# A change to a kernel

A Trainium2 kernel in Tile. Each change is traced through the code before it is run; then its result is given, and at the end why.

## The inputs

From the reference program:

~~~python
D_MODEL = 1024
BATCH = 1
SEQ = 256
DEPTH = 2
GRID_W = 64
CTX_LEN = 256
N_EVEN = (DEPTH + 1) // 2
N_ODD = DEPTH // 2
HEAD_DIM = 64
ATTN_HEADS = (D_MODEL // 2) // HEAD_DIM
ATTN_KV_HEADS = ATTN_HEADS // 4
ATTN_GROUP = ATTN_HEADS // ATTN_KV_HEADS
WINDOW = 128
ATTN_BLOCK = 128
ROPE_BASE = 10000.0
HGRN_EXPAND = 128
HGRN_WIDTH = D_MODEL // 2
HGRN_HEADS = HGRN_WIDTH // HGRN_EXPAND
HGRN_DK = HGRN_EXPAND
HGRN_DV = HGRN_EXPAND
CHUNK = 64
RET_HEADS = 4
RET_DK = D_MODEL // RET_HEADS
RET_DV = 2 * RET_DK
RET_BASE = 10000.0
FFN_HIDDEN = -(-8 * D_MODEL // (3 * 256)) * 256
A_Q = ATTN_HEADS * HEAD_DIM
A_KV = ATTN_KV_HEADS * HEAD_DIM
EVEN_PARTS = (('a_q', A_Q), ('a_k', A_KV), ('a_v', A_KV), ('b_q', HGRN_WIDTH), ('b_ff', HGRN_WIDTH),
              ('b_fb', HGRN_WIDTH), ('b_i', HGRN_WIDTH), ('b_g', HGRN_WIDTH))
EVEN_IN = A_Q + 2 * A_KV + 5 * HGRN_WIDTH
EVEN_OUT = A_Q + HGRN_HEADS * HGRN_DV
ODD_OUT = RET_HEADS * RET_DV
EPS = 1e-6
DN_HEADS = 8
def setup_inputs(seed=0):
    out = dict(first_inputs(seed))
    for name, value in second_inputs(seed + 1).items():
        if name != "x":
            out[name + "_2"] = value
    return out
def setup_inputs(seed=0):
    import zlib
    import numpy as np
    out = dict(_drawn_inputs(seed))
    spreads = {}
    factors = {'norm_g': 4.031,
     'attn_qk_norm_g': 8.0,
     'attn_sink': 8.0,
     'hgrn_out_norm_g': 8.0,
     'hgrn_lb': 8.0,
     'norm_mix_2': 4.818,
     'dn_norm_2': 7.643,
     'swa_q_norm_2': 8.0,
     'swa_k_norm_2': 8.0,
     'swa_sinks_2': 3.885,
     'norm_ffn_2': 3.041,
     'ffn_conv_b_2': 5.245}
    for name, (base, spread) in spreads.items():
        noise = np.random.default_rng([zlib.crc32(name.encode()), seed]).standard_normal(out[name].shape)
        drawn = base * np.exp(spread * noise) if base else spread * noise
        out[name] = jnp.asarray(drawn.astype(out[name].dtype))
    for name, factor in factors.items():
        out[name] = (out[name] * factor).astype(out[name].dtype)
    return out
~~~

## The kernel

This version passes the check below. Parts that the changes do not touch are left out, as marked.

~~~python
from contextlib import ExitStack, contextmanager
import numpy as np
import concourse.bass as bass
import concourse.tile as tile
from concourse import mybir
from concourse.ap import AP
from concourse._compat import with_exitstack
F32 = mybir.dt.float32
F32R = mybir.dt.float32r
I32 = mybir.dt.int32
AF = mybir.ActivationFunctionType
ALU = mybir.AluOpType
AX = mybir.AxisListType
PSUM = bass.MemoryType.PSUM
P = 128
D = 1024
NEG = -1.0e30
EPS = 1e-6
FFH = 2816
NFB = FFH // P
def _consts():
    c = {}
# ... lines 23 to 38 left out
    c["rmask"] = f(np.tile((np.arange(512) % 64 != 0)[None], (P, 1)))
# ... lines 40 to 43 left out
    for tb in range(2):
# ... lines 45 to 48 left out
    c["pinv"] = np.tile(pinv[None], (P, 1))
    groups = {"even": [k for k in c if k in ("rmask",) or k[:4] in ("acos", "asin")],
              "lev": [k for k in c if k.startswith("lev")]}
    groups["main"] = [k for k in c if not any(k in g for g in groups.values())]
    cols, arrs = {}, {}
    for g, names in groups.items():
        off = 0
        for k in names:
            cols[k] = (off, off + c[k].shape[1])
            off += c[k].shape[1]
        arrs[g] = np.ascontiguousarray(np.concatenate([c[k] for k in names], 1).astype(np.float32))
# ... lines 60 to 77 left out
_COLS, _ARRS = _consts()
def _rev(ap):
    dims = [list(d) for d in ap.ap]
    s, n = dims[-1]
    dims[-1] = [-s, n]
    return AP(ap.tensor, ap.offset + s * (n - 1), dims)
class Net:
    def __init__(self, ctx, tc, I, out):
        self.ctx, self.tc, self.nc, self.I, self.out = ctx, tc, tc.nc, I, out
        self.n = 0
        e = ctx.enter_context
        self.cp = e(tc.tile_pool(name="cp", bufs=1, reuse_waits="tile"))
        self.wp = e(tc.tile_pool(name="wp", bufs=2))
        self.st = e(tc.tile_pool(name="st", bufs=4))
        self.mpool = e(tc.tile_pool(name="mp", bufs=1, reuse_waits="tile"))
        self.gran, self.pool_every = 0, 4
    def t(self, pool, shape, dtype=F32, tag=None, bufs=None):
        self.n += 1
        kw = {} if bufs is None else {"bufs": bufs}
        return pool.tile(list(shape), dtype, tag=tag or f"u{self.n}", name=f"{tag or 'u'}_{self.n}", **kw)
    @contextmanager
    def psum(self, **banks):
        assert sum(banks.values()) == 8
        self.n += 1
        self.banks = banks
        with self.tc.tile_pool(name=f"ps{self.n}", bufs=1, space=PSUM, reuse_waits="tile") as self.ps:
            for tag in ("acc", "mod", "rc", "sm"):
                if tag in banks:
                    self.bank(tag)
            yield
    def bank(self, tag):
        if tag not in self.banks:
            tag = "acc" if tag == "mod" else "sm"
        return self.t(self.ps, [P, 512], tag=tag, bufs=self.banks[tag])
    def acc(self):
        return self.bank("acc")
    def sm(self):
        return self.bank("sm")
    def rc(self):
        return self.bank("rc")
    def sw(self):
        return self.bank("mod")
    def col(self, w=1, tag="col"):
        return self.t(self.st, [P, w], tag=f"{tag}{w}", bufs=8 if w == 1 else 3)
    def const(self, pool, group):
        a = _ARRS[group]
        ct = self.t(pool, a.shape, I32 if a.dtype == np.int32 else F32, tag=f"k_{group}", bufs=1)
        self.nc.sync.dma_start(ct, self.I[f"k_{group}"])
        return ct
    def c(self, name, group=None):
        a, b = _COLS[name]
        return (self.cmain if group is None else group)[:, a:b]
    def rsqrt(self, ss, w, scale):
        v = self.col(w, "rv")
        self.nc.gpsimd.tensor_scalar(v, ss, scale, EPS, ALU.mult, ALU.add)
        r = self.col(w, "rr")
        self.nc.gpsimd.tensor_tensor(r, v, self.neghalf[:, 0:w], ALU.pow)
        return r
    def split(self, hi, lo, src, lo_eng=None):
        self.nc.scalar.copy(hi, src)
        (lo_eng or self.nc.vector).tensor_tensor(lo, src, hi.bitcast(F32), ALU.subtract)
# ... lines 139 to 141 left out
        raw = v(self.t(self.wp, [P, 1024], tag="raw", bufs=4))
# ... lines 143 to 151 left out
    def mm3(self, out, ah, al, bh, bl, start, stop):
        mm = self.nc.tensor.matmul
        mm(out, lhsT=ah, rhs=bh, start=start, stop=False)
        mm(out, lhsT=ah, rhs=bl, start=False, stop=False)
        mm(out, lhsT=al, rhs=bh, start=False, stop=stop)
    def proj_tm(self, h, tbs, w, c0, cw, evac, rows=None, kbs=None, tail=0):
        kbs = list(range(w.shape[0] // P)) if kbs is None else list(kbs)
        per = min(len(kbs), 1024 // cw)
        outer = tail * per >= len(kbs)
        accs = {} if outer else {tb: self.acc() for tb in tbs}
        k0s = list(range(0, len(kbs), per))
        def load(k0):
            ks = kbs[k0:k0 + per]
            if rows is not None:
                srcs = rows(ks, c0, cw)
            else:
                s = w[ks[0] * P:(ks[-1] + 1) * P, c0:c0 + cw].rearrange("(k p) n -> p k n", p=P)
                srcs = [(0, P, 0, len(ks), s)]
            wh, wl = self.wload(srcs, len(ks), cw)
            return [(k, wh[:, j, :], wl[:, j, :]) for j, k in enumerate(ks)]
        def mul(tb, n, k, wh, wl):
            hh, hl = h(k)
            s = slice(n * P, n * P + P)
            self.mm3(accs[tb][:, :cw], hh[:, s], hl[:, s], wh, wl, k == kbs[0], k == kbs[-1])
        cut = len(k0s) - tail
        for k0 in k0s[:cut]:
            for kw in load(k0):
                for n, tb in enumerate(tbs):
                    mul(tb, n, *kw)
        last = [kw for k0 in k0s[cut:] for kw in load(k0)]
        for n, tb in enumerate(tbs):
            if outer:
                accs[tb] = self.acc()
            for kw in last:
                mul(tb, n, *kw)
            evac(tb, accs[tb][:, :cw])
    def proj_narrow(self, h, tbs, w, c0, cw, evac):
        for o in range(0, cw, 256):
            self.proj_tm(h, tbs, w, c0 + o, 256, lambda tb, pa, s=slice(o, o + 256): evac(tb, s, pa), tail=2)
    def wfm(self, w, c0):
        g = []
        for k0 in (0, 4):
            s = w[k0 * P:(k0 + 4) * P, c0:c0 + 256].rearrange("(k p) n -> p k n", p=P)
            g.append(self.wload([(0, P, 0, 4, s)], 4, 256))
        return lambda k: (g[k // 4][0][:, k % 4], g[k // 4][1][:, k % 4])
    def fm_block(self, h, t0, t1, wt, fb, out):
        s = slice(fb * P, fb * P + P)
        mm = self.nc.tensor.matmul
        for k in range(8):
            wh, wl = wt(k)
            hh, hl = h(k)
            mm(out, lhsT=wh[:, s], rhs=hh[:, t0:t1], start=k == 0, stop=False)
            mm(out, lhsT=wh[:, s], rhs=hl[:, t0:t1], start=False, stop=False)
            mm(out, lhsT=wl[:, s], rhs=hh[:, t0:t1], start=False, stop=k == 7)
    def fm_pair(self, h, T, w, c0):
        wt = self.wfm(w, c0)
        for f0 in range(0, 2, 512 // T):
            pa = self.acc().rearrange("p (f t) -> p f t", t=T)
            for f in range(512 // T):
                self.fm_block(h, 0, T, wt, f0 + f, pa[:, f])
            yield slice(f0, f0 + 512 // T), pa
    def setup(self):
        nc, I = self.nc, self.I
        self.cmain = self.const(self.cp, "main")
        self.ident = self.c("ident")
        self.neghalf = self.t(self.cp, [P, 40], tag="neghalf")
        nc.gpsimd.memset(self.neghalf, -0.5)
        self.half = self.t(self.cp, [P, 16], tag="half")
        nc.gpsimd.memset(self.half, 0.5)
        self.ones2 = self.t(self.cp, [P, 2], tag="ones2")
        nc.gpsimd.memset(self.ones2, 1.0)
        rows = self.t(self.wp, [P, 1024], tag="raw", bufs=4)[:96, :P]
        r8 = lambda a: a.rearrange("(k p) -> k p", p=P)
        self.vidx = {}
        at = 0
        def put(key, ap):
            nonlocal at
            n = ap.shape[0]
            nc.sync.dma_start(rows[at:at + n], ap)
            self.vidx[key] = at
            at += n
        put("c", I["c"].rearrange("o (k p) -> (o k) p", p=P))
        put("cc", r8(I["c_ctx"]))
        put("c2", I["c_2"].rearrange("o (k p) -> (o k) p", p=P))
        put("ng", I["norm_g"].rearrange("l s (k p) -> (l s k) p", p=P))
        put("nm", I["norm_mix_2"].rearrange("l (k p) -> (l k) p", p=P))
        put("nf", I["norm_ffn_2"].rearrange("l (k p) -> (l k) p", p=P))
        put("lb", I["hgrn_lb"].rearrange("l (k p) -> (l k) p", p=P))
        pt = self.sm()
        nc.tensor.transpose(pt[:, :at], rows[:at], self.ident[:at, :at])
        self.vc = self.t(self.cp, [P, 96], tag="vcols")
        nc.vector.tensor_copy(self.vc[:, :at], pt[:, :at])
        self.ones = self.t(self.cp, [P, 32], tag="ones")
        nc.gpsimd.memset(self.ones, 1.0)
        sil = self.sil = self.t(self.cp, [P, 24], tag="sil")
        nc.scalar.activation(sil, self.vc[:, 0:24], AF.Silu)
        self.cond = []
        for keys in ((0, 8), (16,)):
            s = self.t(self.cp, [P, 8, 32], tag=f"cond{len(self.cond)}")
            nc.gpsimd.memset(s, 0.0)
            for m, o in enumerate(keys):
                nc.vector.tensor_copy(s[:, :, m], sil[:, o:o + 8])
            self.cond.append(s)
    def vcol(self, key, i, n=8):
        a = self.vidx[key] + i * n
        return self.vc[:, a:a + n]
    def mods(self, w, bias, cond, nm):
        self.n += 1
        cols = self.t(self.mpool, [P, 2, 48], tag="modcols", bufs=4)
        dram = self.tc.dram_tile([nm, 6 * D], F32, name=f"moddram{self.n}")
        return {"w": w, "bias": bias, "cond": cond, "nm": nm, "cols": cols, "dram": dram}
    def mod_round(self, M, r, big=False):
        nc = self.nc
        w, cond = M["w"], M["cond"]
        pa = self.bank("mod")
        gw = 2 if big else 1
        for k in range(8):
            for g in range(0, 4, gw):
                raw = self.t(self.wp, [P, 1024], tag="raw", bufs=4) if big else self.t(self.mpool, [P, 512], tag="mraw", bufs=3)
                c0 = r * 2048 + g * 512
                nc.sync.dma_start(raw, w[k * P:k * P + P, c0:c0 + gw * 512])
                for q in range(gw):
                    nc.tensor.matmul(pa[32 * (g + q):32 * (g + q) + 32], lhsT=cond[:, k, :], rhs=raw[:, q * 512:q * 512 + 512],
                                     start=k == 0, stop=k == 7)
        self.mod_cols(M, r, pa, range(M["nm"]))
    def mod_sums(self, M, r, pool, v):
        nc = self.nc
        pa = self.bank("mod")
        for g in range(4):
            acc = self.t(pool, [P, 512], tag="macc", bufs=2)
            for k in range(8):
                raw = self.t(self.mpool, [P, 512], tag="mraw", bufs=3)
                c0 = r * 2048 + g * 512
                nc.sync.dma_start(raw, M["w"][k * P:k * P + P, c0:c0 + 512])
                if k:
                    nc.vector.scalar_tensor_tensor(acc, raw, v[:, k:k + 1], acc, ALU.mult, ALU.add)
                else:
                    nc.scalar.activation(acc, raw, AF.Copy, scale=v[:, 0:1])
            nc.tensor.matmul(pa[32 * g:32 * g + 32], lhsT=self.ones, rhs=acc, start=True, stop=True)
        self.mod_cols(M, r, pa, range(1))
    def mod_cols(self, M, r, pa, ms):
        nc = self.nc
        bias, cols, dram = M["bias"], M["cols"], M["dram"]
        row = self.t(self.mpool, [P, 512], tag="modrow", bufs=1)
        nc.gpsimd.memset(row, 0.0)
        for m in ms:
            src = bias[r * 2048:r * 2048 + 2048].rearrange("(g n) -> g n", n=512)
            nc.sync.dma_start(self.quads(row, m), src)
        nc.vector.tensor_tensor(row, pa, row, ALU.add)
        if r > 0:
            for m in ms:
                nc.sync.dma_start(dram[m, r * 2048:r * 2048 + 2048].rearrange("(g n) -> g n", n=512), self.quads(row, m))
        pt = self.bank("mod")
        for j in range(4):
            nc.tensor.transpose(pt[:, j * P:j * P + P], row[:, j * P:j * P + P], self.ident)
        v = pt.rearrange("p (j g q) -> p g j q", j=4, q=32)
        for m in ms:
            nc.vector.tensor_copy(cols[:, m, r * 16:r * 16 + 16].rearrange("p (g j) -> p g j", g=4), v[:, :, :, m])
    def quads(self, row, m):
        return row.rearrange("(g q) n -> g q n", q=32)[:, m]
    def modpair(self, cols, m, shift, scale, gain):
        a = self.t(self.mpool, [P, 8], tag="moda", bufs=4)
        self.nc.vector.scalar_tensor_tensor(a, cols[:, m, scale * 8:scale * 8 + 8], 1.0, gain, ALU.add, ALU.mult)
        return a, cols[:, m, shift * 8:shift * 8 + 8]
    def gate(self, pool, dram, m, sec, bufs=1):
        gt = self.t(pool, [P, D], tag="gate", bufs=bufs)
        self.nc.sync.dma_start(gt, dram[m, sec * D:sec * D + D].unsqueeze(0).to_broadcast([P, D]))
        return gt
    def square(self, x, pool, bufs=2):
        junk = self.t(pool, [P, x.shape[-1]], tag="xs", bufs=bufs)
        ss = self.col()
        self.nc.scalar.activation(junk, x, AF.Square, scale=float(D ** -0.5), accum_out=ss)
        return ss
    def norm_fm_rows(self, x, pool, bank="sm", part=EPS):
        nc = self.nc
        if isinstance(x, tuple):
            src, x = x[0], self.t(pool, [P, D], tag="xin", bufs=4)
            nc.sync.dma_start(x, src)
        ss = self.square(x if part is EPS else x[:, 512:], pool)
        rs = self.col(1, "rs")
        nc.gpsimd.tensor_scalar(ss, ss, part, None, ALU.add)
        nc.gpsimd.tensor_tensor(rs, ss, self.neghalf[:, 0:1], ALU.pow)
        diag = self.t(pool, [P, P], tag="diag", bufs=2)
        nc.vector.tensor_scalar(diag, self.ident, rs, None, ALU.mult)
        pts = []
        for half in range(2):
            pt = self.bank(bank)
            for j in range(4):
                k = half * 4 + j
                nc.tensor.matmul(pt[:, j * P:j * P + P], lhsT=x[:, k * P:k * P + P], rhs=diag, start=True, stop=True)
            pts.append(pt)
        return pts
    def norm_fm_cols(self, pts, ab, h, t0, pool):
        nc = self.nc
        a, b = ab
        hh, hl = h
        for half, pt in enumerate(pts):
            hf = self.t(pool, [P, 4, P], tag="hf", bufs=2)
            for j in range(4):
                k = half * 4 + j
                if j % 2:
                    nc.scalar.activation(hf[:, j], pt[:, j * P:j * P + P], AF.Identity, bias=b[:, k:k + 1], scale=a[:, k:k + 1])
                else:
                    nc.vector.tensor_scalar(hf[:, j], pt[:, j * P:j * P + P], a[:, k:k + 1], b[:, k:k + 1], ALU.mult, ALU.add)
# ... lines 356 to 359 left out
        def make(c0, last=False):
            def evac(tb, pa):
                w = pa.shape[-1]
                tmp = self.t(pool, [P, 512], tag="res", bufs=2)[:, :w]
                g = gt[tb // 2 * 2]
                nc.vector.tensor_tensor(tmp, pa, g[:, c0:c0 + w], ALU.mult)
                xc = x[tb][:, c0:c0 + w]
                (nc.vector if last and c0 else nc.gpsimd).tensor_tensor(xc, xc, tmp, ALU.add)
                if last:
                    (self.norm if c0 else self.norm_half)(tb)
            return evac
        return make
    def out_proj(self, h, tbs, w, x, gt, pool, rows=None, kbs=None):
        ev = self.residual(x, gt, pool)
        for c0 in (0, 512):
            self.proj_tm(h, tbs, w, c0, 512, ev(c0, True), rows=rows, kbs=kbs, tail=c0 // 128)
    def fm_tiles(self):
        hi, lo = self.hT
        return (hi, lo), lambda k: (hi[:, k], lo[:, k])
    def open_h(self, pool, T):
        self.T = T
        self.hT = tuple(self.t(pool, [P, 8, T], F32R, tag=nm) for nm in ("hTh", "hTl"))
    def scratch(self, x, ab):
        self.n += 1
        self.nx, self.nab, self.nss = x, ab(), {}
        self.ns = ExitStack()
        self.npool = self.ns.enter_context(self.tc.tile_pool(name=f"nm{self.n}", bufs=1, side="right", reuse_waits="tile"))
    def ffn(self, h, tbs, w_in, w_out, x, gt, follow, conv=None):
        nc, tc = self.nc, self.tc
        T = len(tbs) * P
        if follow:
            self.scratch(*follow)
        with tc.tile_pool(name=f"ff{self.n}", bufs=1, reuse_waits="tile") as pool:
            nb = 6 if T == 512 else 11
            gt = gt(pool)
            groups = [range(0, 6), range(6, 11)] if T == 512 else [range(0, 11)]
            for js in groups:
                hid = {}
                for j in js:
                    hi = self.t(pool, [P, 2, T], F32R, tag="hidh", bufs=nb)
                    lo = self.t(pool, [P, 2, T], F32R, tag="hidl", bufs=nb)
                    hid[j] = (hi, lo)
                    act = self.t(pool, [P, 2, T], tag="act", bufs=2)
                    c = (w_in, j * 256, FFH + j * 256)
                    for part, f, t, pa in self.first_pair(h, tbs, *c, pool, conv) if j == 0 else self.pairs(h, T, *c):
                        a = act[:, f, t]
                        if part == 1:
                            nc.vector.tensor_tensor(a, pa, a, ALU.mult)
                            self.split(hi[:, f, t], lo[:, f, t], a)
                        elif conv is None:
                            nc.scalar.activation(a, pa, AF.Silu)
                        else:
                            cv, cb = conv
                            for n, blk in enumerate(range(2 * j, 2 * j + 2)):
                                nc.vector.tensor_scalar(a[:, n], pa[:, n], cv[:, 2, blk:blk + 1], cb[:, blk:blk + 1], ALU.mult, ALU.add)
                                for s, tap in ((1, 1), (2, 0)):
                                    nc.vector.scalar_tensor_tensor(a[:, n, s:], pa[:, n, :T - s], cv[:, tap, blk:blk + 1], a[:, n, s:], ALU.mult, ALU.add)
                            nc.scalar.activation(a, a, AF.Silu)
                ev = self.residual(x, gt, pool)
                kbs = [2 * j + fb for j in js for fb in range(2)]
                for c0 in (0, 512):
                    end = js[-1] == 10
                    self.proj_tm(lambda k: (hid[k // 2][0][:, k % 2], hid[k // 2][1][:, k % 2]), tbs, w_out, c0, 512,
                                 ev(c0, end and follow is not None), kbs=kbs, tail=4 if end and c0 else 0)
    def pairs(self, h, T, w, *cols):
        for i, c0 in enumerate(cols):
            for fb, pa in self.fm_pair(h, T, w, c0):
                yield i, fb, slice(0, T), pa
    def first_pair(self, h, tbs, w, c0, c1, pool, together):
        nc = self.nc
        T = len(tbs) * P
        banks = [self.rc().rearrange("p (f t) -> p f t", t=T) for _ in range(2)] if together else None
        got = []
        def rows(ks, _, cw):
            return [(0, P, 0, len(ks), w[ks[0] * P:(ks[-1] + 1) * P, c:c + 256].rearrange("(k p) n -> p k n", p=P), slice(i * 256, i * 256 + 256))
                    for i, c in enumerate((c0, c1))]
        def evac(tb, pa):
            raw = self.t(pool, [P, 512], tag="res", bufs=2)
            nc.scalar.copy(raw, pa)
            t = slice(tb * P, tb * P + P)
            pt = None if together else self.sm().rearrange("p (i f t) -> p i f t", i=2, f=2)
            for i in range(2):
                for f in range(2):
                    nc.tensor.transpose(banks[i][:, f, t] if together else pt[:, i, f], raw[:, (2 * i + f) * P:(2 * i + f) * P + P], self.ident)
            got.append((t, pt))
        self.proj_tm(h, tbs, w, 0, 512, evac, rows=rows, tail=4)
        for t, pt in [(slice(0, T), banks)] if together else got:
            for i in range(2):
                yield i, slice(0, 2), t, pt[i] if together else pt[:, i]
    def bcast_rows(self, pool, ap, w, tag):
        r = self.t(pool, [P, w], tag=tag, bufs=1)
        self.nc.sync.dma_start(r, ap.unsqueeze(0).to_broadcast([P, w]))
        return r
    def softmax_rows(self, S, p, nmx, rs, scale, negsink):
        nc = self.nc
        nc.vector.tensor_reduce(nmx, S, AX.X, ALU.max, negate=True)
        nc.vector.tensor_scalar(nmx, nmx, scale, negsink, ALU.mult, ALU.min)
        nc.scalar.activation(p, S, AF.Exp, bias=nmx, scale=scale, accum_out=rs)
    def even(self, h, M, load, follow):
        nc, tc, I = self.nc, self.tc, self.I
        w = I["even_w_in"][0]
        TBS = [0, 1, 2, 3]
        AQ, AK, BQ, BFF, BFB, BI, BG = 0, 512, 768, 1280, 1792, 2304, 2816
        pool = lambda nm, **kw: tc.tile_pool(name=nm, bufs=1, reuse_waits="tile", **kw)
# ... lines 464 to 482 left out
            def gates_in(pair):
                for nm, c0 in (("ff", BFF), ("fb", BFB), ("q", BQ)):
                    st = src[nm, pair] = half(nm)
                    wt = self.wfm(w, c0 + pair * 256)
                    for fb in range(2):
                        pa = self.acc()
                        self.fm_block(h, 0, 512, wt, fb, pa)
                        nc.scalar.activation(st[fb], pa, AF.Copy, scale=0.5 if nm == "q" else 1.0)
# ... lines 491 to 497 left out
                    def ev_kv(tb, c, pa):
                        nc.scalar.copy(raw[tb][:, 512:], pa[:, :P])
                        nc.scalar.copy(av[:, tb], pa[:, P:])
# ... lines 501 to 532 left out
                def ev_g(tb, c, pa):
                    g = gs[tb][:, c]
                    nc.scalar.activation(g, pa, AF.Tanh, scale=0.5)
                    nc.vector.scalar_tensor_tensor(g, g, 1.0, pa, ALU.add, ALU.mult)
                    g2 = g.rearrange("p (h d) -> p h d", d=P)
                    nc.gpsimd.tensor_tensor(g2, g2, gain.unsqueeze(1).to_broadcast([P, 2, P]), ALU.mult)
# ... lines 539 to 551 left out
    def even_out(self, y, M, x, follow):
        nc, tc, I = self.nc, self.tc, self.I
        wo = I["even_w_out"][0]
        def rows(ks, c0, cw):
            r = []
            for i, k in enumerate(ks):
                if k < 4:
                    r.append((0, 64, i, i + 1, wo[k * 64:k * 64 + 64, c0:c0 + cw].unsqueeze(1)))
                    r.append((64, P, i, i + 1, wo[256 + k * 64:256 + k * 64 + 64, c0:c0 + cw].unsqueeze(1)))
                else:
                    r.append((0, P, i, i + 1, wo[k * P:k * P + P, c0:c0 + cw].unsqueeze(1)))
            return r
        self.scratch(x, follow)
        with tc.tile_pool(name="evo", bufs=1, reuse_waits="tile") as rp:
            gates = {2 * m: self.gate(rp, M["dram"], m, 2, 2) for m in range(2)}
            self.out_proj(y, [0, 1, 2, 3], wo, x, gates, rp, rows=rows)
    def hgrn_head(self, hp, ke, imask, hd, raw, lo2, hi2, v):
# ... lines 569 to 573 left out
        T = lambda: self.t(hp, [P, 512], tag="T", bufs=3)
        A = [self.t(hp, [P, 512], tag=f"A{d}{hd % 2}") for d in range(2)]
# ... lines 576 to 587 left out
        for d, kk in enumerate(sig):
            C = T() if d else C0
# ... lines 590 to 599 left out
            E = T()
# ... lines 601 to 615 left out
        for d in range(2):
            S = self.rc()
# ... lines 618 to 646 left out
        for n0 in (0, 4):
            U = [self.rc() for _ in range(2)]
# ... lines 649 to 667 left out
        for tb in range(4):
# ... lines 669 to 682 left out
        rs = self.rsqrt(ss, 4, 1.0 / P)
        nc.vector.tensor_tensor(tb3(sig[1]), tb3(o), rs.unsqueeze(2).to_broadcast([P, 4, P]), ALU.mult)
        yield
    def even_prep(self, ap, ke, raw, qT, kT):
        nc, I = self.nc, self.I
        gain = self.t(ap, [P, 10, 64], tag="qkg")
# ... lines 689 to 691 left out
        for tb in (2, 3, 0, 1):
# ... lines 693 to 730 left out
    def even_attention(self, ap, qT, kT, av, tbs):
        nc, tc, I = self.nc, self.tc, self.I
# ... lines 733 to 737 left out
        def scores(tb, g0, kv):
# ... lines 739 to 742 left out
            for g in range(2):
                S = self.sm()[:, :nk]
# ... lines 745 to 774 left out
        before = None
        for u in [(tb, g0, kv) for tb in tbs for g0 in (0, 2) for kv in range(2)]:
# ... lines 777 to 779 left out
            before = now
            yield
        output(*before)
    def load_x(self, pool, src, tag):
        r = []
        for tb in range(2):
            xt = self.t(pool, [P, D], tag=f"{tag}{tb}")
            self.nc.sync.dma_start(xt, src[tb * P:tb * P + P])
            r.append(xt)
        return r
    def norm_half(self, tb):
        if tb < len(self.nx):
            ss = self.square(self.nx[tb][:, :512], self.npool)
            self.nc.gpsimd.tensor_scalar(ss, ss, EPS, None, ALU.add)
            self.nss[tb] = ss
    def norm(self, tb):
        if tb < len(self.nx):
            pts = self.norm_fm_rows(self.nx[tb], self.npool, part=self.nss[tb])
            self.norm_fm_cols(pts, self.nab[tb // 2], self.hT, tb * P, self.npool)
    def normed(self):
        self.ns.close()
        return self.fm_tiles()[1]
    def layer_even(self, M, load):
        I = self.I
        TBS = [0, 1, 2, 3]
        cols = M["cols"]
        src = [I[nm][0, tb * P:tb * P + P] for nm in ("x", "ctx") for tb in range(2)]
        self.scratch([(a,) for a in src], lambda: None)
        pts = [self.norm_fm_rows(a, self.npool, banks) for a, banks in zip(self.nx, ("acc", "rc", "sm", "sm"))]
        self.mod_round(M, 0, big=True)
        ab = [self.modpair(cols, m, 0, 1, self.vcol("ng", 0)) for m in range(2)]
        for tb in TBS:
            self.norm_fm_cols(pts[tb], ab[tb // 2], self.hT, tb * P, self.npool)
        return lambda: self.even(self.normed(), M, load, lambda: [self.modpair(cols, m, 3, 4, self.vcol("ng", 1)) for m in range(2)])
    def even_ffn(self, x, M, M1, M2, M3, mp):
        I = self.I
        TBS = [0, 1, 2, 3]
        h = self.normed()
        self.mod_round(M1, 0)
        with self.tc.high_priority(-3000):
            for m, rs in ((M1, (1, 2)), (M2, (0, 1, 2)), (M3, (0, 1, 2))):
                for r in rs:
                    self.mod_sums(m, r, mp, self.sil[:, 0:8] if m is M1 else self.sil[:, 16:24])
        self.ffn(h, TBS, I["ffn_w_in"][0], I["ffn_w_out"][0], x, lambda p: {tb: self.gate(p, M["dram"], tb // 2, 5, 2) for tb in (0, 2)},
                 (x, lambda: [self.modpair(M1["cols"], m, 0, 1, self.vcol("ng", 2)) for m in range(2)]))
    def odd(self, h, x, M):
        nc, tc, I = self.nc, self.tc, self.I
        w, wo = I["odd_w_in"][0], I["odd_w_out"][0]
        TBS = [0, 1, 2, 3]
        with tc.tile_pool(name="od", bufs=1, reuse_waits="tile") as op:
            rope = self.const(op, "rope")
            co, si = rope[:, 0:256], rope[:, 256:512]
            for hp2 in range(2):
                yh = self.t(op, [P, 8, 256], F32R, tag="oyh", bufs=1)
                yl = self.t(op, [P, 8, 256], F32R, tag="oyl", bufs=1)
                for hd in (2 * hp2, 2 * hp2 + 1):
                    dec = self.t(op, [P, 4, 256], tag="dec", bufs=2)
                    nc.sync.dma_start(dec, I["k_dec"][:, hd * 1024:hd * 1024 + 1024].rearrange("p (s t) -> p s t", s=4))
                    v = self.t(op, [P, 4, 512], tag="ov", bufs=2)
                    self.proj_tm(h, TBS, w, 2048 + hd * 512, 512, lambda tb, pa: nc.scalar.copy(v[:, tb], pa), tail=0 if hd else 4)
                    fm = {}
                    for nm, c0, T in (("q", 0, 256), ("k", 1024, 512)):
                        wt = self.wfm(w, c0 + hd * 256)
                        tl = self.t(op, [P, 2, T], tag=f"o{nm}", bufs=2)
                        pas = []
                        for fb in range(2):
                            pa = self.acc()
                            self.fm_block(h, 0, T, wt, fb, pa[:, :T])
                            pas.append(pa)
                        if T == 512:
                            for fb in range(2):
# ... lines 851 to 866 left out
                    for s2 in range(2):
                        S = self.sm()
# ... lines 869 to 875 left out
                    for tb in range(2):
# ... lines 877 to 881 left out
                        nc.scalar.activation(y, o, AF.Square, accum_out=ss)
                        rs = self.rsqrt(ss, 1, 1.0 / 512)
                        nc.vector.scalar_tensor_tensor(y, o, rs, gs[:, tb], ALU.mult, ALU.mult)
                        py = self.sm()
                        for j in range(4):
# ... lines 887 to 889 left out
                if hp2 == 0:
                    gate = self.gate(op, M["dram"], 0, 2)
                else:
                    self.scratch(x[:2], lambda: [self.modpair(M["cols"], 0, 3, 4, self.vcol("ng", 3))])
                ev = self.residual(x, {0: gate}, op)
                for c0 in (0, 512):
                    self.proj_tm(lambda k, a=yh, b=yl: (a[:, k], b[:, k]), [0, 1], wo[hp2 * 1024:hp2 * 1024 + 1024], c0, 512, ev(c0, hp2 > 0),
                                 tail=hp2 * c0 // 128)
    def layer_odd(self, x, M, M1, done, room):
        I = self.I
        h = self.normed()
        done()
        self.odd(h, x, M)
        h = self.normed()
        self.setup2(room("c2"))
        self.open_h(room("h2"), 256)
        self.ffn(h, [0, 1], I["ffn_w_in"][1], I["ffn_w_out"][1], x, lambda p: {0: self.gate(p, M["dram"], 0, 5)},
                 (x[:2], lambda: [self.modpair(M1["cols"], 0, 0, 1, self.vcol("nm", 0))]))
    def setup2(self, cp):
        nc, I = self.nc, self.I
# ... lines 910 to 915 left out
        for i, nm in enumerate(("m_gt", "m_le")):
            nc.vector.tensor_copy(self.swmask[:, i * P:i * P + P], self.c(nm))
        with self.tc.tile_pool(name="s2", bufs=1, reuse_waits="tile") as sp:
# ... lines 919 to 961 left out
    def mixer2(self, h, x, M, l):
        nc, tc, I = self.nc, self.tc, self.I
        w = I["w_in_2"][l]
        TBS = [0, 1]
        Z, AB, SQ, SK, GA, GB = 3072, 4096, 4112, 5136, 5392, 6416
        pool = lambda name, **kw: tc.tile_pool(name=name, bufs=1, reuse_waits="tile", **kw)
        def gates(dst, c0):
            for hf in range(2):
                s = slice(hf * 512, hf * 512 + 512)
                self.proj_tm(h, TBS, w, c0 + hf * 512, 512, lambda tb, pa, s=s: nc.scalar.activation(dst[tb][:, s], pa, AF.Tanh, scale=0.5))
# ... lines 972 to 976 left out
                def ev_k(tb, pa):
                    nc.scalar.copy(sraw[tb][:, 1024:], pa[:, :256])
                    nc.vector.tensor_copy(dn.abr[:, tb], pa[:, 256:])
                def kab(ks, c0, cw):
                    r = lambda a, n: w[ks[0] * P:(ks[-1] + 1) * P, a:a + n].rearrange("(k p) n -> p k n", p=P)
                    return [(0, P, 0, len(ks), r(SK, 256), slice(0, 256)), (0, P, 0, len(ks), r(AB, 16), slice(256, 272))]
# ... lines 983 to 1017 left out
                def ev_z(tb, pa, hf=hf):
                    g = gz[tb][:, hf * 512:hf * 512 + 512].rearrange("p (h d) -> p h d", d=P)
                    pz = pa.rearrange("p (h d) -> p h d", d=P)
                    nc.scalar.activation(g, pz, AF.Tanh, scale=0.5)
                    nc.vector.scalar_tensor_tensor(g, g, 1.0, pz, ALU.add, ALU.mult)
                    nc.gpsimd.tensor_tensor(g, g, gain.unsqueeze(1).to_broadcast([P, 4, P]), ALU.mult)
# ... lines 1024 to 1039 left out
                        def ev_b(tb, pa, hf=hf):
                            c = yb[tb][:, hf * 512:hf * 512 + 512]
                            nc.vector.scalar_tensor_tensor(c, c, 1.0, pa, ALU.add, ALU.mult)
# ... lines 1043 to 1047 left out
                def ev_a(tb, pa, hf=hf):
                    c = yb[tb][:, hf * 512:hf * 512 + 512]
                    a = ga[tb][:, hf * 512:hf * 512 + 512]
                    nc.vector.scalar_tensor_tensor(a, a, 1.0, pa, ALU.add, ALU.mult)
                    nc.gpsimd.tensor_tensor(a, a, c, ALU.add)
                    pt = self.sm()
                    for j in range(4):
                        nc.tensor.transpose(pt[:, j * P:j * P + P], a[:, j * P:j * P + P], self.ident)
                    s = slice(tb * P, tb * P + P)
                    self.split(mh[:, hf * 4:hf * 4 + 4, s], ml[:, hf * 4:hf * 4 + 4, s], pt.rearrange("p (j t) -> p j t", t=P))
# ... lines 1058 to 1064 left out
        nc, I = self.nc, self.I
# ... lines 1066 to 1074 left out
        for tb in range(2):
# ... lines 1076 to 1106 left out
    def swa(self, ap, sraw, heads, out):
# ... lines 1108 to 1110 left out
        def queries(tb, kv):
            qh, ql = (self.t(ap, [P, 4, P], F32R, tag=nm, bufs=2) for nm in ("sqh", "sql"))
            pq = self.sm()
            for j in range(4):
                h0 = (kv * 8 + 2 * j) * 64
                nc.tensor.transpose(pq[:, j * P:j * P + P], sraw[tb][:, h0:h0 + P], self.ident)
            self.split(qh, ql, pq.rearrange("p (h t) -> p h t", t=P))
            return qh, ql
        def scores(tb, kv, gg, qh, ql):
# ... lines 1120 to 1125 left out
            for g0 in range(0, 4, per):
                S = self.sm()
                mask = (self.swmask[:, 256 - nk:] if tb else self.swmask[:, P:]).unsqueeze(1).to_broadcast([P, per, nk])
                nc.tensor.matmul(S, lhsT=self.identr, rhs=mask, start=True, stop=False)
                for j in range(per):
                    for i, (q, k) in enumerate(((qh, kTh), (qh, kTl), (ql, kTh))):
                        nc.tensor.matmul(S[:, j * nk:j * nk + nk], lhsT=q[r, g0 + j], rhs=k[r, kv, 0:nk],
                                         start=False, stop=j == per - 1 and i == 2)
# ... lines 1134 to 1138 left out
                for j in range(per):
                    g = g0 + j
                    nc.scalar.activation(Pm[:, g], S3[:, j], AF.Exp, bias=nmx[:, g:g + 1], scale=qso[:, g:g + 1], accum_out=rsum[:, g:g + 1])
            nc.vector.tensor_tensor(es, so, nmx, ALU.add)
            nc.scalar.activation(es, es, AF.Exp)
# ... lines 1144 to 1160 left out
        before = None
        for tb in range(2):
            for kv in range(2):
                q = queries(tb, kv)
                for gg in range(2):
# ... lines 1166 to 1168 left out
                    before = now
                    yield
        output(*before)
    def layer2(self, x, l, M, M1):
        I, cols = self.I, M["cols"]
        self.mixer2(self.normed(), x, M, l)
        h = self.normed()
        fcv = self.convs[l][1]
        self.ffn(h, [0, 1], I["w_up_2"][l], I["w_down_2"][l], x, lambda p: {0: self.gate(p, M["dram"], 0, 5)},
                 M1 and (x, lambda: [self.modpair(M1["cols"], 0, 0, 1, self.vcol("nm", l + 1))]), conv=(fcv[:, 0:3], fcv[:, 3]))
    def run(self):
        tc, nc, I = self.tc, self.nc, self.I
        with ExitStack() as right:
            pool = lambda st, name: st.enter_context(tc.tile_pool(name=name, bufs=1, side="right", reuse_waits="tile"))
            cx, h1 = ExitStack(), ExitStack()
            with self.psum(acc=2, sm=3, rc=2, mod=1):
                self.setup()
                M = [self.mods(I["mod_w"][l], I["mod_b"][l], self.cond[0], 2) for l in range(2)]
                M += [self.mods(I["w_ada_2"][l], I["b_ada_2"][l], self.cond[1], 1) for l in range(2)]
                self.open_h(h1.enter_context(tc.tile_pool(name="h1", bufs=1, reuse_waits="tile")), 512)
                even = self.layer_even(M[0], lambda: self.load_x(pool(right, "xp"), I["x"][0], "x") + self.load_x(pool(cx, "cx"), I["ctx"][0], "c"))
                even = even()
                x = next(even)
            with self.psum(acc=4, sm=3, mod=1), h1, cx:
                next(even, None)
                with tc.tile_pool(name="ma", bufs=1, reuse_waits="tile") as mp:
                    self.even_ffn(x, *M, mp)
                    self.layer_odd(x, M[1], M[2], cx.close, lambda nm: pool(right, nm))
            with self.psum(acc=3, sm=2, rc=2, mod=1):
                self.layer2(x[:2], 0, M[2], M[3])
                self.layer2(x[:2], 1, M[3], None)
                for tb in range(2):
                    nc.sync.dma_start(self.out[0, tb * P:tb * P + P], x[tb])
class Delta:
    def __init__(self, net, pool, h, w, l):
        self.net, self.nc, self.op, self.h, self.w, self.l = net, net.nc, pool, h, w, l
        net.n += 1
        self.ldram = net.tc.dram_tile([P, 1024], F32, name=f"ldram{net.n}")
        self.tdram = [net.tc.dram_tile([P, 256], F32, name=f"tdram{net.n}_{i}") for i in range(2)]
        self.cols8 = {nm: net.t(pool, [P, 2, 8], tag=f"d{nm}")
                      for nm in ("beta", "g", "gc", "neg", "k1", "kss", "ke", "tj", "sq", "kp", "qe")}
        self.gl = net.t(pool, [P, 8, 2, 2], tag="dgl")
        self.abr = net.t(pool, [P, 2, 16], tag="abr")
        self.kf, self.kT, self.wT, self.q = ([net.t(pool, [P, 4, P], tag=f"{nm}{pr}") for pr in range(4)] for nm in ("kf", "kT", "wT", "q"))
        self.W, self.LT, self.R = ([net.t(pool, [P, 4, 64], tag=f"{nm}{pr}") for pr in range(4)] for nm in ("W", "LT", "R"))
    def B(self, tag, bufs=2, pool=None):
        return self.net.t(pool or self.op, [P, 4, P], tag=tag, bufs=bufs)
    def pr8(self, nm, pr):
        return self.cols8[nm][:, :, 2 * pr:2 * pr + 2].rearrange("p t h -> p h t")
    @staticmethod
    def u3(a):
        return a.rearrange("p (u t) -> p u t", t=P)
    @staticmethod
    def uc(a):
        return a[:, :256].rearrange("p (u t) -> p u t", t=64)
    def chunks(self, out, l, r):
        for u in range(4):
            for c in range(2):
                s = slice(c * 64, c * 64 + 64)
                self.nc.tensor.matmul(out[s, u * 64:u * 64 + 64], lhsT=l(u, s), rhs=r(u, s), start=True, stop=True)
        return self.uc(out)
    @staticmethod
    def u4(a):
        return a.rearrange("p (h b) t -> p h b t", b=2)
    def wide(self, nm, pr, n=P):
        return self.pr8(nm, pr).unsqueeze(3).to_broadcast([P, 2, 2, n])
    def gates(self):
        net, nc, I, l = self.net, self.nc, self.net.I, self.l
# ... lines 1237 to 1239 left out
        wide = lambda v: v.unsqueeze(1).to_broadcast([P, 2, 8])
        nc.scalar.activation(beta, self.abr[:, :, 8:], AF.Tanh, scale=0.5)
        nc.vector.tensor_scalar(beta, beta, 0.5, 0.5, ALU.mult, ALU.add)
        nc.vector.tensor_tensor(a, self.abr[:, :, :8], wide(db), ALU.add)
        nc.scalar.activation(e, a, AF.Abs)
        nc.scalar.activation(e, e, AF.Exp, scale=-1.0)
# ... lines 1246 to 1252 left out
        for i, nm in enumerate(("tri", "blk")):
            for tb in range(2):
                nc.tensor.matmul(pg[:, i * 16 + tb * 8:i * 16 + tb * 8 + 8], lhsT=net.c(nm), rhs=g[:, tb], start=True, stop=True)
        for tb in range(2):
# ... lines 1257 to 1268 left out
        dcv, _ = net.convs[self.l]
        for _, pa in net.fm_pair(self.h, 256, self.w, c0 + pair * 256):
# ... lines 1271 to 1279 left out
    def row_sums(self, pr, G):
        for u in range(4):
            hd, tb = 2 * pr + u // 2, u % 2
            self.nc.tensor.matmul(G[:, u * P:u * P + P], lhsT=self.cols8["g"][:, tb, hd:hd + 1].to_broadcast([P, P]),
                                  rhs=self.net.c("tri"), start=True, stop=True)
        return self.u3(G)
    def keys(self, pr):
# ... lines 1287 to 1303 left out
        G = self.chunks(net.rc(), lambda u, s: self.cols8["g"][s, hd(u)[0], hd(u)[1]:hd(u)[1] + 1].to_broadcast([64, 64]), lambda u, s: net.c("trc")[s])
# ... lines 1305 to 1337 left out
    def levels(self, vp, prs):
        net, nc, u3, u4 = self.net, self.nc, self.u3, self.u4
        R, LT = self.R, self.LT
# ... lines 1341 to 1356 left out
        for pr in prs:
            F = self.full[pr % 2]
# ... lines 1359 to 1380 left out
    def values(self, pr):
        net, nc, u3, u4 = self.net, self.nc, self.u3, self.u4
        vf = self.B("tmp")
        self.conv_silu(2048, pr, vf, nc.vector)
        vp = net.sm()
        for u in range(4):
            nc.tensor.transpose(vp[:, u * P:u * P + P], vf[:, u], net.ident)
        nc.vector.tensor_tensor(u4(self.kf[pr]), u4(u3(vp)), self.wide("sq", pr), ALU.mult)
# ... lines 1389 to 1391 left out
        for tb in range(2):
# ... lines 1393 to 1435 left out
    def turn(self, ys):
        net, nc = self.net, self.nc
        hi, lo = ([net.t(self.op, [P, 2, 2, P], F32R, tag=f"{nm}{pr}") for pr in range(4)] for nm in ("kT", "q"))
        for tb, g, y in ys:
            py = net.sm()
            for i in range(4):
                nc.tensor.transpose(py[:, i * P:i * P + P], y[:, i], net.ident)
            for j in range(2):
                v = py[:, j * 256:j * 256 + 256].rearrange("p (h t) -> p h t", t=P)
                net.split(hi[2 * g + j][:, :, tb], lo[2 * g + j][:, :, tb], v)
        flat = lambda a, i: a[:, i].rearrange("p b t -> p (b t)")
        return lambda k: (flat(hi[k // 2], k % 2), flat(lo[k // 2], k % 2))
@with_exitstack
def tile_net(ctx: ExitStack, tc: tile.TileContext, ins, out: bass.AP):
    Net(ctx, tc, ins, out).run()
_INS = ["x", "c", "ctx", "c_ctx", "mod_w", "mod_b", "norm_g", "ffn_w_in", "ffn_w_out", "even_w_in", "even_w_out",
# ... lines 1452 to 1455 left out
def kernel(**inputs):
# ... lines 1457 to 1464 left out
    for key, a in arrays.items():
        ins[key[3:-5]] = nc.dram_tensor(key, a.shape, mybir.dt.from_np(a.dtype), kind="ExternalInput").ap()
    out = nc.dram_tensor("out_0_dram", (1, 256, D), F32, kind="ExternalOutput").ap()
# ... lines 1468 to 1472 left out
~~~

## The check

Each version is built for the chip and then run in the instruction-level simulator with its race detector on. The run must end, and the outputs must be finite and agree with the reference within bounds. A version can fail by a data race, a semaphore race, a deadlock, NaN or inf, wrong values, a read of memory that it has not written, or a refusal by the build. The simulator fills memory that was never written with NaN and refuses most reads of bytes that still belong to an earlier tile. Tile gives a tile its slot at its first write; tiles of one tag take their slots in the order in which the code first writes them, while other ready work may be reordered; a deadlock over slots is found when the kernel is built. The race detector takes semaphore waits and drains, with what follows from them, as order. Queue order serves between TensorE's matmuls and transposes, except in the row-tile case below; on another engine it does not order a compute instruction's write after an earlier compute instruction's read, whatever the distance. It also counts as data races, when nothing orders them, two engines on one PSUM bank and 32-partition quadrant, reads included; two matmuls from different row tiles of one tiling mode into one bank and quadrant; and two Pool instructions in which different Q7 cores both read or both write the same 16 partitions, the cores being counted from each operand's start partition. A wait on an engine's compute instruction covers its earlier compute instructions. Most reads of SBUF or PSUM bytes last written under another tensor's name are refused, padding included.

## Change 1, to the kernel above

~~~diff
--- before.py
+++ after.py
@@ -1,4 +1,5 @@
 from contextlib import ExitStack, contextmanager
+from itertools import chain
 import numpy as np
 import concourse.bass as bass
 import concourse.tile as tile
@@ -241,17 +242,20 @@
         nc.tensor.transpose(pt[:, :at], rows[:at], self.ident[:at, :at])
         self.vc = self.t(self.cp, [P, 96], tag="vcols")
         nc.vector.tensor_copy(self.vc[:, :at], pt[:, :at])
-        self.ones = self.t(self.cp, [P, 32], tag="ones")
-        nc.gpsimd.memset(self.ones, 1.0)
-        sil = self.sil = self.t(self.cp, [P, 24], tag="sil")
+        self.ones = self.t(self.cp, [P, 2, 32], tag="ones")
+        nc.gpsimd.memset(self.ones, 0.0)
+        for m in range(2):
+            nc.gpsimd.memset(self.ones[:, m, m:m + 1], 1.0)
+        sil = self.t(self.cp, [P, 24], tag="sil")
         nc.scalar.activation(sil, self.vc[:, 0:24], AF.Silu)
-        self.cond = []
+        self.cond, self.vs = [], []
         for keys in ((0, 8), (16,)):
             s = self.t(self.cp, [P, 8, 32], tag=f"cond{len(self.cond)}")
             nc.gpsimd.memset(s, 0.0)
             for m, o in enumerate(keys):
                 nc.vector.tensor_copy(s[:, :, m], sil[:, o:o + 8])
             self.cond.append(s)
+            self.vs.append([sil[:, o:o + 8] for o in keys])
     def vcol(self, key, i, n=8):
         a = self.vidx[key] + i * n
         return self.vc[:, a:a + n]
@@ -259,7 +263,7 @@
         self.n += 1
         cols = self.t(self.mpool, [P, 2, 48], tag="modcols", bufs=4)
         dram = self.tc.dram_tile([nm, 6 * D], F32, name=f"moddram{self.n}")
-        return {"w": w, "bias": bias, "cond": cond, "nm": nm, "cols": cols, "dram": dram}
+        return {"w": w, "bias": bias, "cond": self.cond[cond], "vs": self.vs[cond], "nm": nm, "cols": cols, "dram": dram}
     def mod_round(self, M, r, big=False):
         nc = self.nc
         w, cond = M["w"], M["cond"]
@@ -274,21 +278,29 @@
                     nc.tensor.matmul(pa[32 * (g + q):32 * (g + q) + 32], lhsT=cond[:, k, :], rhs=raw[:, q * 512:q * 512 + 512],
                                      start=k == 0, stop=k == 7)
         self.mod_cols(M, r, pa, range(M["nm"]))
-    def mod_sums(self, M, r, pool, v):
+    def mod_sums(self, M, r, pool):
         nc = self.nc
         pa = self.bank("mod")
+        vs = M["vs"][:M["nm"] if r == 0 else 1]
         for g in range(4):
-            acc = self.t(pool, [P, 512], tag="macc", bufs=2)
+            accs = [self.t(pool, [P, 512], tag=f"macc{m}", bufs=2 - m) for m in range(len(vs))]
             for k in range(8):
                 raw = self.t(self.mpool, [P, 512], tag="mraw", bufs=3)
                 c0 = r * 2048 + g * 512
                 nc.sync.dma_start(raw, M["w"][k * P:k * P + P, c0:c0 + 512])
-                if k:
-                    nc.vector.scalar_tensor_tensor(acc, raw, v[:, k:k + 1], acc, ALU.mult, ALU.add)
-                else:
-                    nc.scalar.activation(acc, raw, AF.Copy, scale=v[:, 0:1])
-            nc.tensor.matmul(pa[32 * g:32 * g + 32], lhsT=self.ones, rhs=acc, start=True, stop=True)
-        self.mod_cols(M, r, pa, range(1))
+                for v, acc in zip(vs, accs):
+                    if k:
+                        nc.vector.scalar_tensor_tensor(acc, raw, v[:, k:k + 1], acc, ALU.mult, ALU.add)
+                    else:
+                        nc.scalar.activation(acc, raw, AF.Copy, scale=v[:, 0:1])
+            for m, acc in enumerate(accs):
+                nc.tensor.matmul(pa[32 * g:32 * g + 32], lhsT=self.ones[:, m], rhs=acc, start=m == 0, stop=m == len(accs) - 1)
+            if g == 3:
+                self.mod_cols(M, r, pa, range(len(vs)))
+            yield
+    def fill(self, n):
+        for _ in range(n):
+            next(self.todo, None)
     def mod_cols(self, M, r, pa, ms):
         nc = self.nc
         bias, cols, dram = M["bias"], M["cols"], M["dram"]
@@ -381,7 +393,7 @@
         self.hT = tuple(self.t(pool, [P, 8, T], F32R, tag=nm) for nm in ("hTh", "hTl"))
     def scratch(self, x, ab):
         self.n += 1
-        self.nx, self.nab, self.nss = x, ab(), {}
+        self.nx, self.nab, self.nss = x, ab, {}
         self.ns = ExitStack()
         self.npool = self.ns.enter_context(self.tc.tile_pool(name=f"nm{self.n}", bufs=1, side="right", reuse_waits="tile"))
     def ffn(self, h, tbs, w_in, w_out, x, gt, follow, conv=None):
@@ -399,6 +411,7 @@
                     hi = self.t(pool, [P, 2, T], F32R, tag="hidh", bufs=nb)
                     lo = self.t(pool, [P, 2, T], F32R, tag="hidl", bufs=nb)
                     hid[j] = (hi, lo)
+                    self.fill(1 if T == 512 else 2)
                     act = self.t(pool, [P, 2, T], tag="act", bufs=2)
                     c = (w_in, j * 256, FFH + j * 256)
                     for part, f, t, pa in self.first_pair(h, tbs, *c, pool, conv) if j == 0 else self.pairs(h, T, *c):
@@ -788,6 +801,8 @@
             r.append(xt)
         return r
     def norm_half(self, tb):
+        if tb == 0:
+            self.nab = self.nab()
         if tb < len(self.nx):
             ss = self.square(self.nx[tb][:, :512], self.npool)
             self.nc.gpsimd.tensor_scalar(ss, ss, EPS, None, ALU.add)
@@ -815,11 +830,7 @@
         I = self.I
         TBS = [0, 1, 2, 3]
         h = self.normed()
-        self.mod_round(M1, 0)
-        with self.tc.high_priority(-3000):
-            for m, rs in ((M1, (1, 2)), (M2, (0, 1, 2)), (M3, (0, 1, 2))):
-                for r in rs:
-                    self.mod_sums(m, r, mp, self.sil[:, 0:8] if m is M1 else self.sil[:, 16:24])
+        self.todo = chain.from_iterable(self.mod_sums(m, r, mp) for m, rs in ((M1, (0, 1, 2)), (M2, (0, 1, 2)), (M3, (0, 1, 2))) for r in rs)
         self.ffn(h, TBS, I["ffn_w_in"][0], I["ffn_w_out"][0], x, lambda p: {tb: self.gate(p, M["dram"], tb // 2, 5, 2) for tb in (0, 2)},
                  (x, lambda: [self.modpair(M1["cols"], m, 0, 1, self.vcol("ng", 2)) for m in range(2)]))
     def odd(self, h, x, M):
@@ -837,6 +848,7 @@
                     nc.sync.dma_start(dec, I["k_dec"][:, hd * 1024:hd * 1024 + 1024].rearrange("p (s t) -> p s t", s=4))
                     v = self.t(op, [P, 4, 512], tag="ov", bufs=2)
                     self.proj_tm(h, TBS, w, 2048 + hd * 512, 512, lambda tb, pa: nc.scalar.copy(v[:, tb], pa), tail=0 if hd else 4)
+                    self.fill(4)
                     fm = {}
                     for nm, c0, T in (("q", 0, 256), ("k", 1024, 512)):
                         wt = self.wfm(w, c0 + hd * 256)
@@ -1183,8 +1195,8 @@
             cx, h1 = ExitStack(), ExitStack()
             with self.psum(acc=2, sm=3, rc=2, mod=1):
                 self.setup()
-                M = [self.mods(I["mod_w"][l], I["mod_b"][l], self.cond[0], 2) for l in range(2)]
-                M += [self.mods(I["w_ada_2"][l], I["b_ada_2"][l], self.cond[1], 1) for l in range(2)]
+                M = [self.mods(I["mod_w"][l], I["mod_b"][l], 0, 2) for l in range(2)]
+                M += [self.mods(I["w_ada_2"][l], I["b_ada_2"][l], 1, 1) for l in range(2)]
                 self.open_h(h1.enter_context(tc.tile_pool(name="h1", bufs=1, reuse_waits="tile")), 512)
                 even = self.layer_even(M[0], lambda: self.load_x(pool(right, "xp"), I["x"][0], "x") + self.load_x(pool(cx, "cx"), I["ctx"][0], "c"))
                 even = even()
~~~

### Trace

1. The diff, in order.
- Import: `from itertools import chain`.
- `setup`: `self.ones` goes from [P,32] all ones to [P,2,32] of zeros with `ones[:, m, m:m+1]` set to 1.0. `self.sil` becomes the local `sil`; `self.vs` holds [P,8] slices of it per condition set.
- `mods`: takes an index and stores `cond` and `vs`.
- `mod_sums`: becomes a generator with one yield per `g`, one or two accumulators (tags `macc0` with 2 bufs, `macc1` with 1), and one or two matmuls per quadrant of the `mod` bank.
- `fill(n)`: new, advances `self.todo`.
- `scratch`: stores `ab` uncalled; `norm_half(0)` calls it.
- `ffn`: `fill(1)` or `fill(2)` per `j`. `odd`: `fill(4)` per head.
- `even_ffn`: `mod_round(M1, 0)` and the low-priority block go; `self.todo` replaces them.
- `run`: passes indices 0 and 1 to `mods`.

2. The `ones` tile. `memset(self.ones, 0.0)` writes all 64 columns, then two [P,1] memsets write columns 0 and 33 (m=1, column 1). All three are Pool instructions starting at partition 0, so each Q7 core rewrites its own 16 partitions. The overlapping writes are of one tile, and Tile derives the write-after-write dependency and the later TensorE read. `ones[:, m]` is a contiguous [P,32] stationary operand with every byte written. Growth is 128 bytes per partition. The read closes on `nc.gpsimd.memset(self.ones, 0.0)`.

3. The vectors. `put` places c at columns 0–7, c_ctx at 8–15, c_2 at 16–23. `vs[0]` is `[sil[:, 0:8], sil[:, 8:16]]`, `vs[1]` is `[sil[:, 16:24]]`. The old calls passed `sil[:, 0:8]` for M1 and `sil[:, 16:24]` otherwise, so the values agree. `run` gives index 0 with nm 2 and index 1 with nm 1. The only printed use of `self.sil` was in `even_ffn`, which is replaced.

4. The matmul pair. For M1 r=0, `vs` has two entries. g=0: `raw` k=0 goes through ScalarE into both accumulators; k=1..7 go through VectorE adds in place. Then m=0 has start True, stop False on `pa[0:32]`, and m=1 has start False, stop True. Does the second add correctly, and does a later start wipe it? By the Trainium skill's PSUM page, a start clears the bits of the bank in the written quadrants only, and g=0..3 use four different quadrants. In quadrant g, m=0 gives row 0 = sum0 and zeros in rows 1–31; m=1 adds sum1 to row 1 and zero elsewhere. `quads(row, m)` picks row 32g+m, so the bias and the result meet on the same rows. With one entry, start and stop are both True and row 0 holds the sum. At g=3 all 128 partitions have been written before `mod_cols` reads `pa`. Both matmuls use all 128 contraction rows, so no two row tiles meet in a bank.

5. The `mod` bank across yields. `pa` now stays live while other code is emitted between `next` calls, with `mod=1` buffer. Can another request for that bank fall inside? In the second `psum(acc=4, sm=3, mod=1)`, `rc` falls back to `sm`, and `mod` goes to `pa` and to `pt` in `mod_cols`. `pt` follows the last read of `pa`, `nc.vector.tensor_tensor(row, pa, row, ALU.add)`. The next round's `pa` follows the copies out of `pt`. No printed line of `ffn`, `first_pair`, `proj_tm` or `odd` asks for `sw()` or `bank("mod")`; lines of `odd` are left out and are not guessed at. The slot chain is acyclic in code order.

6. Counting the fills. Steps available: M1 3×4=12, M2 12, M3 12, so 36. Even `ffn` has T=512 and eleven `j` (0–5, 6–10): 11 steps. `odd` has four heads: 16, running total 27. The odd `ffn` has T=256 and eleven `j` of 2: 22, running total 49. Step 36 is met at 27+9, in `j`=4 of the odd `ffn`, inside the second `psum` block and inside pool `ma`. Is a generator left alive when `ma` closes? No: the 36th step emits `mod_cols` before its yield, and step 37 exhausts the chain. `fill(2)` in `layer2` then meets an empty chain, closed by `next(self.todo, None)`.

7. Producer before consumer, in code order, since Tile reads dependencies from it.
- M1 r=0 is done at step 4, `j`=3 of the even `ffn`. Its reader is `modpair(M1["cols"], m, 0, 1, ...)` for m=0,1. If called at `scratch`, as before, it would read unwritten columns; now `norm_half(0)` calls it in the final group's evacuation, after step 11. Columns 0–15 of both m are written, since r=0 uses `range(len(vs))` = 2.
- M1 r=1 is done at step 8: DRAM sections 2 and 3. `odd` reads section 2 after two heads.
- M1 r=2 is done at step 12, the first `fill(4)` of `odd`. Columns 32–39 are read by `modpair(..., 3, 4, ...)` at hp2=1, after step 27. Section 5 is read by `gate` at the start of the odd `ffn`.
- M2 r=0 is done at step 16, and its `modpair` comes at the end of the odd `ffn`. M2 is complete at 24 and M3 at 36, both before `layer2`.

8. The deferred `nab`. Does every `scratch` meet `norm_half(0)` exactly once before `norm` indexes `self.nab`? `evac` with `last` calls `norm_half` for c0=0 and `norm` for c0=512; the c0=0 projection runs fully first and starts with tb=0. In `even_out`, `out_proj` passes `ev(c0, True)`. In `ffn`, only the group ending at 10 has `last`. In `odd`, only hp2=1. `layer_even` passes `lambda: None` and calls `norm_fm_cols` with its own `ab`, so `nab` is unused there. The last `ffn` has follow None and `last` False. The `mixer2` scratch call is left out; its output projection is not judged.

9. Do the lambdas bind names that later change? `M`, `M1` and `cols` are arguments or locals fixed within each call, so the late call sees the same objects. The `moda` tag has four slots and at most two new tiles per layer; reused slots belong to norms two uses back.

10. Slots and deadlock. `mraw` has three slots; each `raw` is now read by two instructions at r=0 and freed after both. The four-slot bound of code order is unaffected. `macc1` has one slot: g=1's `macc1` waits for g=0's m=1 matmul, which needs `macc1` of g=0 and `pa`, and follows the m=0 matmul on `macc0` of g=0. `macc0` alternates two. No wait points to a later tile of the same tag.

11. Space. `ma` goes from 4 KiB to 6 KiB, plus 128 bytes in `cp`. The pools in `odd` and `wload` are partly left out, so the total cannot be formed; the growth is small.

12. Weighing. The riskiest new access is the late `modpair` on M1's columns, closed by the fourth `fill` preceding `norm_half(0)`; next is the accumulation in one quadrant, closed by `start=m == 0`. The remaining exposure is 2 KiB of SBUF and use of the `mod` bank in lines left out. No step ended in a fault, so the forecast is that the version passes.

Verdict before the run: it passes the check (chance of passing: 86 in 100).

### Result

The version passed the check.

## Why change 1 passed

A near version read memory that it had not written, or went out of bounds:

~~~text
RuntimeError: Attempt to read data for sbuf tensor modcols_20_111 (id: 17) accessed memory that's uninitialized
~~~

From that version to this one:

~~~diff
--- before.py
+++ after.py
@@ -394,5 +394,5 @@
     def scratch(self, x, ab):
         self.n += 1
-        self.nx, self.nab, self.nss = x, ab(), {}
+        self.nx, self.nab, self.nss = x, ab, {}
         self.ns = ExitStack()
         self.npool = self.ns.enter_context(self.tc.tile_pool(name=f"nm{self.n}", bufs=1, side="right", reuse_waits="tile"))
@@ -802,4 +802,6 @@
         return r
     def norm_half(self, tb):
+        if tb == 0:
+            self.nab = self.nab()
         if tb < len(self.nx):
             ss = self.square(self.nx[tb][:, :512], self.npool)
~~~

The change empties the start of `even_ffn`: `mod_round(M1, 0)`, which wrote M1's columns before `ffn` began, is replaced by `self.todo`, and nothing is emitted until `fill` runs. `ffn` calls `self.scratch(*follow)` before its first `self.fill(1 if T == 512 else 2)`. Calling `ab()` there would run `modpair(M1["cols"], m, 0, 1, ...)` on columns that nothing has written.

The near version did that with `self.nx, self.nab, self.nss = x, ab(), {}`. Its message names `modcols_20_111`. Counting `self.n` through `psum`, `setup` and `mods` gives M[0]'s tile 18 and M[1]'s tile 20, so the tile is M1's.

The passing version stores `ab` and calls it in `norm_half` under `if tb == 0:`. In this `ffn` that happens while the group ending at 10 is evacuated, after eleven fills. Four yields complete M1's round 0, and `range(len(vs))` covers both values of m, so columns 0 to 15 are written first.

The deciding rule comes from the message and the code: outside loops, and with no dependency added by hand, Tile orders a read after a write only when the code emits the write earlier. The two matmuls per quadrant add correctly through `start=m == 0`, as the Trainium skill's PSUM page states.

The trace in hindsight. The forecast was right. Step 7 decided it, naming the early call at `scratch` as a read of unwritten columns; step 8 checked the later call.

Step 9, "at most two new tiles per layer", is false: the even layer makes two in `layer_even`, two through `even_out` and two through `even_ffn`, six in all; two is the count per use.

Step 10, "each `raw` is now read by two instructions at r=0", holds only for M1; M2 and M3 have one vector, so one reader. Its "four-slot bound of code order" is wrong too: `mraw`, the tag it speaks of, has three slots, as the same step says.

The recounts of 36 steps, 11, 16 and 22 fills, and 4 to 6 KiB hold. Steps 5, 8 and 11 rested partly on left-out lines of `odd`, `mixer2` and `wload`; the pass settles bank use, the late call and space for this check. A chip run is not run.

To carry over. When a producer is turned into a generator advanced in steps, check every consumer's point in the emitted code, eager arguments such as `ab()` included, and count the steps emitted before each first read.
